# A change to a kernel

A Trainium2 kernel in raw Bass. Each change is traced through the code before it is run; then its result is given, and at the end why.

## The inputs

From the reference program:

~~~python
D_MODEL = 1024
BATCH = 1
SEQ = 512
DEPTH = 1
D_MIX = D_MODEL
ATT_HEADS = 8
ATT_HEAD_DIM = 64
ATT_WIDTH = ATT_HEADS * ATT_HEAD_DIM
DILATED_PATTERNS = ((128, 1), (512, 4), (2048, 16))
Q_BLOCK = 128
ROPE_THETA = 10000.0
GLA_HEADS = 4
GLA_KEY_DIM = 64
GLA_VAL_DIM = 128
GLA_KEY_WIDTH = GLA_HEADS * GLA_KEY_DIM
GLA_VAL_WIDTH = GLA_HEADS * GLA_VAL_DIM
GLA_GATE_RANK = 16
GLA_GATE_NORMALIZER = 16.0
GLA_CHUNK = 64
IN_SPLITS = (ATT_WIDTH, ATT_WIDTH, ATT_WIDTH, GLA_KEY_WIDTH, GLA_KEY_WIDTH,
             GLA_VAL_WIDTH, GLA_VAL_WIDTH, GLA_GATE_RANK)
D_IN = sum(IN_SPLITS)
N_EXPERTS = 32
TOP_K = 4
D_FF = D_MODEL
SWIGLU_LIMIT = 7.0
SWIGLU_ALPHA = 1.702
MOE_BLOCK = 128
NORM_EPS = 1e-6
N_MOD = 6
CHUNK = 64
D_MIX_2 = D_MODEL
D_POOL = D_MIX_2 // 2
POOL_WINDOWS = (2, 4, 8, 16)
N_POOL_GROUPS = len(POOL_WINDOWS)
POOL_GROUP = D_POOL // N_POOL_GROUPS
D_RWKV = D_MIX_2 - D_POOL
RWKV_HEAD = 64
N_RWKV_HEADS = D_RWKV // RWKV_HEAD
DECAY_LORA = 64
def setup_inputs(seed=0):
    out = dict(first_inputs(seed))
    for name, value in second_inputs(seed + 1).items():
        if name != "x":
            out[name + "_2"] = value
    return out
def setup_inputs(seed=0):
    import zlib
    import numpy as np
    out = dict(_drawn_inputs(seed))
    spreads = {}
    factors = {'b_gate_up': 6.79,
     'b_down': 8.0,
     'g_post_ffn': 3.218,
     'pool_scale_2': 3.828,
     'a0_2': 3.377,
     'k_k_2': 7.205,
     'k_a_2': 2.739,
     'gn_gain_2': 3.206,
     'gn_bias_2': 7.855}
    for name, (base, spread) in spreads.items():
        noise = np.random.default_rng([zlib.crc32(name.encode()), seed]).standard_normal(out[name].shape)
        drawn = base * np.exp(spread * noise) if base else spread * noise
        out[name] = __import__('jax').numpy.asarray(drawn.astype(out[name].dtype))
    for name, factor in factors.items():
        out[name] = (out[name] * factor).astype(out[name].dtype)
    return out
~~~

## The kernel

This version passes the check below. Parts that the changes do not touch are left out, as marked.

~~~python
from contextlib import ExitStack
import numpy as np
import concourse.bass as bass
from concourse import mybir
F32 = mybir.dt.float32
F32R = mybir.dt.float32r
I32 = mybir.dt.int32
U32 = mybir.dt.uint32
ALU = mybir.AluOpType
ACT = mybir.ActivationFunctionType
AX = mybir.AxisListType
P = 128
S = 512
NT = S // P
D = 1024
KT = D // P
HA, DA = 8, 64
HG, DK, DV = 4, 64, 128
RANK = 16
D_IN = 3 * HA * DA + 2 * HG * DK + 2 * HG * DV + RANK
QA, KA, VA = 0, 512, 1024
QG, KG, VG, RG, LR = 1536, 1792, 2048, 2560, 3072
NE, TOPK = 32, 4
SLOTS = 32
QUARTERS = 4
EXTRA = (S * TOPK) // (SLOTS + 1)
NBLK = NE + EXTRA
PLACES = -(-S // SLOTS)
CODES = NE * PLACES
LINE = 32
ENDS = 2 * P
# ... lines 32 to 38 stand in the diff
AHEAD = 4
PART = CHUNK // QUARTERS
GLU = PART // 2
GN_EPS = 64e-5
EPS = 1e-6
LIMIT, ALPHA = 7.0, 1.702
GLU_MAX = float(ALPHA * LIMIT / (1.0 + np.exp(-ALPHA * LIMIT)))
CH = 64
D_IN2 = 3200
NF2 = D_IN2 // P
LOG_DECAY = float(np.exp(-0.5))
WINDOWS = (2, 4, 8, 16)
MU0, W00, A00, KK0, KA0, RK0, GG0, GB0, PS0 = 0, 13, 17, 21, 25, 29, 33, 37, 41
NCOL = 45
NCOL1 = 4 * KT
BLOCK, ONES, CUM, SUF, BEFORE, CAUSAL = range(6)
IDENT = 6
# ... lines 56 to 112 left out
    pos = np.arange(16)
# ... lines 114 to 117 left out
        self.sem, self.n = sem, 0
# ... lines 119 to 128 left out
        self.sb = lambda n, s, dt=F32, at=None: (at or ctx).enter_context(nc.sbuf_tensor(n, s, dt))
        self.sem = lambda n: ctx.enter_context(nc.semaphore(n))
# ... lines 131 to 139 left out
        def sem(name):
            own.append(self.nc.alloc_semaphore(name))
            return own[-1]
# ... lines 143 to 145 left out
        return self.pp[n // 2][:, (n % 2) * 512:(n % 2) * 512 + 512]
def flat(ap):
    return ap.rearrange("p a b -> p (a b)")
def persistent(k):
    k.ident = k.sb("ident", [P, P])
    k.eps = k.sb("eps", [P, LINE])
    k.dest = k.sb("dest", [P, NT, TOPK], I32)
    k.gates = k.sb("gates", [P, NT, TOPK])
    k.gate_e = k.sb("gate_e", [P, NT, NE])
def routing(k, scope):
    k.top = k.sb("top", [P, NT, 8], at=scope)
    k.onehot = k.sb("onehot", [P, NT, TOPK, NE], at=scope)
    k.slots = k.sb("slots", [P, CODES], I32, at=scope)
    k.lane = k.sb("unit_lane", [P, P], at=scope)
    k.place = k.sb("place", [P, NT, TOPK], at=scope)
    k.inside = k.sb("inside", [P, NT, TOPK], at=scope)
# ... lines 162 to 168 stand in the diff
    nc, d = k.nc, k.d
    k.sq = k.sb("sq", [P, NSQ - 1, P], at=front)
# ... lines 171 to 177 stand in the diff
    scratch = flat(k.x[:])
    by_tile = lambda n: scratch[:, n * NT * KW:(n + 1) * NT * KW].rearrange("p (t n) -> p t n", t=NT)
    la, k.kl, tmp = by_tile(0), by_tile(1), scratch[:, 2 * NT * KW:3 * NT * KW]
    lrT, w_lr = tmp[0:32, 0:S], tmp[0:32, S:S + KW]
    cross = scratch[:, 3 * NT * KW:4 * NT * KW].rearrange("p (a h n) -> p a h n", a=2, n=DA // 2)
    WB = 512
    HEAD = D // WB
    ROWS = 4 * D // WB
    WM = 256
    NIN = D_IN // WM
    WIDE = D_IN - (NIN - 1) * WM
    SLICES = (0, 1, 2, 3, NIN - 1, 6, 7, 8, 9, 4, 5, 10)
    LR_AT, LAST = SLICES.index(NIN - 1), NIN - 1
# ... lines 191 to 197 stand in the diff
        acc = sb("mod_acc", [P, 2, WB])
        gain = sb("gain", [P, D])
        table = sb("rope_table", [P, NT, 2, 2, DA // 2])
        col = sb("col_1", [P, NCOL1])
        ccol = sb("ccol", [P, 3, KT])
        s_col = sb("scale_col", [P, KT])
        b_col = sb("shift_col", [P, KT])
        b_row = (k.slots[0:1, :].bitcast(F32), k.onehot[0:1].rearrange("p t c e -> p (t c e)"))
        sumsq = sb("sumsq", [P, NT])
        rstd = sb("rstd", [P, NT])
        squares = lambda t: normed(t)
        normed = lambda t: k.proj[:, t, D:2 * D]
        turned = lambda q: k.proj[:, q // 2, D_IN - D + q % 2 * S:D_IN - D + (q % 2 + 1) * S]
        silu_c = ccol[:, 1, :]
        c_in = col[:, 0:KT]
        b_shift = lambda half: col[:, KT + 4 * half:KT + 4 * half + 4]
# ... lines 214 to 272 left out
        first = lambda j: SLICES[j] * WM
# ... lines 274 to 288 left out
        def weights(n):
            kind, j, part = items[n]
            if n in (3, 4):
                return k.proj[:, 2 * n - 6:2 * n - 4, 0:2 * WB].rearrange("p t (k n) -> p t k n", k=2)
# ... lines 293 to 297 left out
        def rows_of(n, q):
            return weights(n)[:, q // 2, q % 2, :] if n in (3, 4) else weights(n)[:, q, :]
# ... lines 300 to 303 left out
        with nc.Block() as block:
            @block.sync
            def _(sp):
                sp.dma_start(col[:], d["cols_1"]).then_inc(col_in, 16)
                sp.dma_start(k.x[:], d["x"].rearrange("(t p) n -> p t n", p=P)).then_inc(x_in, 16)
                for n, (kind, j, part) in enumerate(items):
# ... lines 310 to 323 left out
                    if kind == "in":
                        w = w_in[:, :, first(j):first(j) + width(j)]
# ... lines 326 to 328 left out
                    if n in (3, 4):
                        for t in range(2):
                            sp.dma_start(weights(n)[:, t], w[:, 2 * t:2 * t + 2, :]).then_inc(stage_in[place(n)], 16)
                        continue
                    sp.dma_start(weights(n), w).then_inc(stage_in[place(n)], 16)
            @block.scalar
            def _(act):
# ... lines 336 to 349 left out
                def mod_copy(b):
                    act.wait_ge(mod_ps, b + 1)
                    act.activation(flat(k.mod[:])[:, b * WB:(b + 1) * WB], k.bank(0), ACT.Copy
                                   ).then_inc(mod_done, 1)
                def shift_copy(half):
                    act.wait_ge(shift_done, 2 * half + 2)
                    act.activation(b_row[half], k.bank(shift_bank[half])[0:1, :], ACT.Copy
                                   ).then_inc(shift_copied, 1)
                def modulate(half):
# ... lines 359 to 362 left out
                    for q in range(4 * half, 4 * half + 4):
                        act.wait_ge(h_ready, q + 1)
                        act.activation(hT[:, 0, q, :], turned(q), ACT.Copy).then_inc(hT_high, 1)
                def high(j):
# ... lines 367 to 370 left out
                    act.activation(of_slice(w_hi, j), weights(n), ACT.Copy).then_inc(w_high, 1)
                def turned_copy(n):
                    t, part = n // 2, n % 2
                    act.wait_ge(turn_ps, n + 1)
                    act.activation(k.proj[:, t, part * S:(part + 1) * S], k.bank(turn_bank[n]), ACT.Copy
                                   ).then_inc(qkT_ready, 1)
                def decayed_copy(t):
                    act.wait_ge(qkdT_ps, t + 1)
                    act.activation(k.proj[:, t, QG:QG + 2 * KW], k.bank(decayed_bank[t]), ACT.Copy
                                   ).then_inc(qkdT_ready, 1)
                def beside(j, t):
                    if (j, t) == (5, 3):
                        act.wait_ge(lr_ps, 1)
                        act.wait_ge(w_lr_in, 16)
                        act.activation(lrT[0:RANK, :], k.bank(2)[0:RANK, :], ACT.Copy).then_inc(lr_ready, 1)
# ... lines 386 to 422 left out
                for t in range(NT):
                    for half in range(2):
                        act.wait_ge(x_turned, 2 * t + half + 1)
                        out = k.proj[:, 2 * half:2 * half + 2, D_IN - D:].rearrange("p a (b s) -> p a b s", b=2)
                        act.activation(out[:, :, :, t * P:(t + 1) * P],
                                       k.bank(4 + 2 * (t % 2) + half).rearrange("p (a b n) -> p a b n", a=2, b=2),
                                       ACT.Copy).then_inc(xT_ready, 1)
# ... lines 430 to 435 left out
                for j in range(NIN):
                    if 2 <= j < 2 + ROWS:
                        mod_copy(j - 2)
                    for t in range(NT):
                        act.wait_ge(proj_ps, j * NT + t + 1)
                        kind = ACT.Silu if first(j) + WM > RG else ACT.Copy
                        out = k.proj[:, t, first(j):first(j) + width(j)]
                        if width(j) > WM:
                            act.activation(out[:, WM:], k.bank(4 + t)[:, WM:width(j)], ACT.Copy)
# ... lines 445 to 456 left out
            def _(pe):
# ... lines 458 to 486 left out
                def project(j, qs=range(KT)):
# ... lines 488 to 490 left out
                    for t in range(NT):
# ... lines 492 to 494 left out
                        for q in qs:
                            if j == 0 and t == 0:
                                pe.wait_ge(hT_ready, q + 1)
                            for a, b in ((0, hi), (0, lo), (1, hi)):
                                mm = pe.matmul(k.bank(4 + t)[:, 0:w], hT[:, a, q, tt], b[:, q, :],
# ... lines 500 to 504 left out
                def turn(n):
                    t, part = n // 2, n % 2
                    for q in range(4):
                        at = part * S + q * P
                        mm = pe.transpose(k.bank(turn_bank[n])[:, q * P:(q + 1) * P], k.proj[:, t, at:at + P],
                                          k.ident[:])
                    mm.then_inc(turn_ps, 1)
                def turn_decayed(t):
                    for q in range(4):
                        at = QG + q * P
                        mm = pe.transpose(k.bank(decayed_bank[t])[:, q * P:(q + 1) * P], k.proj[:, t, at:at + P],
                                          k.ident[:])
                    mm.then_inc(qkdT_ps, 1)
                def beside(j, t):
                    if (j, t) == (5, 3):
                        for n in range(NT):
                            mm = pe.transpose(k.bank(2)[0:RANK, n * P:(n + 1) * P], k.proj[:, n, LR:LR + RANK],
# ... lines 522 to 611 left out
            def _(dve):
# ... lines 613 to 621 left out
                def products(n, a, first):
                    kind, j, part = items[n]
                    arrived(dve, n)
                    for q in range(KT // 2):
                        w = rows_of(n, q)
                        c = silu_c[:, KT // 2 * part + q:KT // 2 * part + q + 1]
                        for side in range(2):
                            at = slice(side * WB // 2, (side + 1) * WB // 2)
                            if part == 0 and q == 0 and first is None:
                                ins = dve.tensor_scalar(a[:, at], w[:, at], c, None, ALU.mult)
                            else:
                                before = first if part == 0 and q == 0 else a
# ... lines 634 to 651 left out
                def low(j):
                    n = items.index(("in", j, 0))
                    dve.wait_ge(w_high, j + 1)
                    dve.tensor_tensor(of_slice(w_lo, j), weights(n), of_slice(w_hi, j).bitcast(F32), ALU.subtract
# ... lines 656 to 666 left out
                def turned_low(half):
                    for q in range(4 * half, 4 * half + 4):
                        dve.wait_ge(hT_high, q + 1)
                        dve.tensor_tensor(hT[:, 1, q, :], turned(q), hT[:, 0, q, :].bitcast(F32), ALU.subtract
# ... lines 671 to 686 left out
                def rotate(t):
                    dve.wait_ge(proj_done, 3 * NT + t + 1)
                    x = k.proj[:, t, 0:2 * S].rearrange("p (h two n) -> p h two n", two=2, n=DA // 2)
# ... lines 690 to 700 left out
                for j in range(2, NIN):
# ... lines 702 to 720 left out
                    if j == 10:
# ... lines 722 to 726 left out
                        part = k.proj[:, :, QG:QG + KW]
# ... lines 728 to 730 left out
                    if j == 11:
                        rotate(3)
                        part = k.proj[:, :, KG:KG + KW]
# ... lines 734 to 742 left out
def mixers(k, front):
    nc, d = k.nc, k.d
    KW, VW = HG * DK, HG * DV
    NCH = S // CH
    pairs = [(i, m) for i in reversed(range(NT)) for m in range(HA // 2)]
    NP = len(pairs)
    PER = HA // 2
    halves = [slice(0, DA), slice(DA, P)]
    FORM_AT = (0, 3, 7, 11)
    OUT_AT = tuple(n + 1 for n in FORM_AT)
    by_vector = lambda p: pairs[p][0] < NT // 2
    copied = [0, 0]
    copy_of = []
    for p in range(NP):
        copied[by_vector(p)] += 1
        copy_of.append((by_vector(p), copied[by_vector(p)]))
# ... lines 759 to 765 stand in the diff
        sem = k.stage_semaphores(ctx)
        scores = sb("scores", [P, 2, S])
        probs = sb("probs", [P, 2, S])
        probsT = sb("probsT", [P, 2, 2, S])
        negmax = sb("negmax", [P, 2 * NP])
        rowsum = sb("rowsum", [P, 2 * NP])
        inv = sb("inv", [P, 2 * NP])
        att = sb("gla_att", [P, HG, P])
        state = sb("gla_state", [P, NCH, 2, DV])
        square = sb("gla_square", [P, 2, VW])
        g_gla = sb("g_gla", [P, DV])
        zeros = flat(k.catT[:, KT // 2:KT // 2 + 2, :])
        by_pair = lambda ap: ap.rearrange("p (a n) -> p a n", a=PER)
        by_head = lambda ap: ap.rearrange("p (h n) -> p h n", h=HG)
        gain_in = sem("g_gla_in")
        zeros_set = sem("zeros_set")
# ... lines 782 to 798 left out
        o_summed = sem("o_summed")
        o_gated = sem("o_gated")
        def copy_probs(eng, p):
            n = (pairs[p][0] + 1) * P
            eng.wait_ge(probsT_ps, 2 * p + 2)
            if p >= 2:
                eng.wait_ge(pv_done, p - 1)
            out = probsT[:, p % 2, :, 0:n]
            src = k.pp[1][:, :].rearrange("p (a n) -> p a n", a=2)[:, :, 0:n]
            if by_vector(p):
                eng.tensor_copy(out, src).then_inc(probsT_ready[1], 1)
            else:
                eng.activation(out, src, ACT.Copy).then_inc(probsT_ready[0], 1)
        def wait_copied(eng, p):
            own, n = copy_of[p]
            eng.wait_ge(probsT_ready[own], n)
        with nc.Block() as block:
# ... lines 816 to 822 stand in the diff
                sp.wait_ge(zeros_out, 16)
            @block.tensor
            def _(pe):
                def score(p):
                    i, m = pairs[p]
                    n = (i + 1) * P
                    if p:
                        pe.wait_ge(scores_masked, 2 * p)
                    for two in range(2):
                        pe.matmul(k.bank(two)[:, 0:n], k.proj[halves[two], i, QA + m * P:QA + (m + 1) * P],
                                  k.proj[halves[two], 0:i + 1, KA + m * P:KA + (m + 1) * P],
                                  start=True, stop=True).then_inc(scores_ps, 1)
                def turn_probs(p):
                    i, m = pairs[p]
                    if p:
                        wait_copied(pe, p - 1)
                    for two in range(2):
# ... lines 840 to 844 left out
                def values(p):
# ... lines 846 to 849 left out
                    for j in range(i + 1):
                        for two in range(2):
                            h = 2 * m + two
                            mm = pe.matmul(k.bank(4 + p // PER % 2)[halves[two], m * P:(m + 1) * P],
                                           k.proj[:, j, VA + h * DA:VA + (h + 1) * DA],
# ... lines 855 to 869 left out
                def form(t):
# ... lines 871 to 875 left out
                    for h in range(HG):
                        r = halves[h % 2]
                        at = h // 2 * P
                        pe.matmul(k.bank(6 + h % 2)[:, at:at + P], k.proj[r, t, KG + at:KG + at + P],
                                  k.proj[r, t, QG + at:QG + at + P], start=True, stop=True)
                    for h in range(HG):
                        for c in range(2):
                            at = 2 * P + h // 2 * DV
                            mm = pe.matmul(k.bank(6 + c)[halves[h % 2], at:at + DV],
                                           k.kl[halves[c], t, h * DK:(h + 1) * DK],
                                           k.proj[halves[c], t, VG + h * DV:VG + (h + 1) * DV],
                                           start=True, stop=True)
                    mm.then_inc(form_ps, 1)
                def outputs(t):
# ... lines 890 to 892 left out
                    for h in range(HG):
                        pe.matmul(out(h), att[:, h, :], k.proj[:, t, VG + h * DV:VG + (h + 1) * DV],
                                  start=(h < 2), stop=True, skip_group_check=True)
                    for h in range(HG):
                        r = halves[h % 2]
                        for c in range(2):
                            at = QG + h // 2 * P + c * CH
                            mm = pe.matmul(out(h)[halves[c], :], k.proj[r, t, at:at + CH],
# ... lines 901 to 915 left out
            def _(act):
# ... lines 917 to 931 left out
                def copy_inverse(g):
                    i = pairs[g * PER][0]
                    act.wait_ge(inv_ps, g + 1)
                    act.activation(k.catT[:, 0:PER, i * P:(i + 1) * P], by_pair(k.bank(6)), ACT.Copy
# ... lines 936 to 947 left out
            def _(dve):
# ... lines 949 to 969 left out
                def gate_gain(t):
                    r = by_head(k.proj[:, t, RG:RG + VW])
# ... lines 972 to 993 left out
                def gate(t):
# ... lines 995 to 997 left out
                    dve.tensor_tensor(split(k.cat[:, t, :]), o, split(k.proj[:, t, RG:RG + VW]), ALU.mult
# ... lines 999 to 1029 left out
def stage_router(k, front):
    nc, d = k.nc, k.d
    with ExitStack() as ctx:
        sb = lambda n, s, dt=F32: k.sb(n, s, dt, at=ctx)
        sem = k.stage_semaphores(ctx)
# ... lines 1035 to 1069 left out
        y_ps = sem("y_ps")
# ... lines 1071 to 1077 left out
        h2T_ready = sem("h2T_ready")
        logits_ps = sem("logits_ps")
        chosen_ready = sem("chosen_ready")
        rank_ps = sem("rank_ps")
        total_ps = sem("total_ps")
        onehots_ready = sem("onehots_ready")
        slots_ps = sem("slots_ps")
        plan_ready = sem("plan_ready")
        plan_ps = sem("plan_ps")
        rank_bank = lambda t: k.bank((1, 3)[t % 2])
        total_bank = k.bank(4)
        with nc.Block() as block:
            @block.sync
            def _(sp):
                sp.dma_start(k.x[:], d["x"].rearrange("(t p) n -> p t n", p=P)).then_inc(x_in, 16)
                sp.dma_start(w_router[:], d["router_w"].rearrange("(k p) n -> p k n", p=P)).then_inc(const_in, 16)
                sp.dma_start(b_router[:], row(d["router_b"][0:1, :])).then_inc(const_in, 16)
# ... lines 1095 to 1103 stand in the diff
                    sp.dma_start(d["h2"][t * P:(t + 1) * P, :], h2[:, t, :]).then_inc(h2_out, 16)
                sp.wait_ge(h2_out, 16 * NT)
                sp.wait_ge(gate2_out, 16)
                sp.wait_ge(x_out, 16 * NT)
            @block.tensor
            def _(pe):
                ident = k.ident[:]
                ones_sq = k.sq[:, ONES, :]
                def turn_cat(t):
                    pe.wait_ge(cat_ready, t + 1)
                    if t >= 2:
                        pe.wait_ge(catT_ready, t - 1)
                    for q in range(KT // 2):
                        mm = pe.transpose(k.bank(t % 2)[:, q * P:(q + 1) * P], k.cat[:, t, q * P:(q + 1) * P], ident)
                    mm.then_inc(cat_ps, 1)
                def project(t, half, parts=(0, 1)):
                    if t >= 2 and half == 0:
# ... lines 1121 to 1123 left out
                    for n in parts:
                        for q in range(half * KT // 2, (half + 1) * KT // 2):
                            mm = pe.matmul(k.pp[1 + t % 2][:, n * 512:(n + 1) * 512],
                                           turned[:, q, t * P:(t + 1) * P],
                                           k.w_out[:, q, n * 512:(n + 1) * 512],
                                           start=(q == 0), stop=(q == KT - 1))
                    if half and parts[-1] == 1:
                        mm.then_inc(y_ps, 1)
# ... lines 1132 to 1163 left out
                pe.wait_ge(k.w_out_in, 16)
# ... lines 1165 to 1207 left out
            def _(act):
# ... lines 1209 to 1211 left out
                def evac(bank0, ps, ready, t):
                    for part in range(2):
                        act.wait_ge(ps, 2 * t + part + 1)
                        act.activation(turned[:, 4 * part:4 * part + 4, t * P:(t + 1) * P],
                                       k.bank(bank0 + part).rearrange("p (a b) -> p a b", b=P),
                                       ACT.Copy).then_inc(ready, 1)
                def y_norm(t):
                    act.wait_ge(y_ps, t + 1)
# ... lines 1220 to 1229 left out
                def cat_copy(t):
                    act.wait_ge(cat_ps, t + 1)
                    act.activation(turned[:, KT // 2:, t * P:(t + 1) * P],
                                   k.bank(t % 2).rearrange("p (a b) -> p a b", b=P), ACT.Copy).then_inc(catT_ready, 1)
# ... lines 1234 to 1338 left out
                dve.tensor_scalar(unit_lane[:], insides, col[:, 0:1], None, ALU.is_equal)
                chain(dve.tensor_scalar(col[:, 3:4], col[:, 3:4], float(PLACES - 1), None, ALU.min))
                dve.scalar_tensor_tensor(col[:, 1:2], col[:, 0:1], float(PLACES), col[:, 3:4], ALU.mult, ALU.add
                                         ).then_inc(plan_ready, 1)
                dve.tensor_scalar(k.table[:, ENDS:ENDS + NE], cnt[0:1, 1, :], -1.0, None, ALU.add)
                dve.tensor_copy(k.table[:, TABLE - 1:TABLE], cnt[0:1, 1, NE - 1:NE])
                dve.tensor_scalar(k.table[:, TABLE - 2:TABLE - 1], cnt[0:1, 1, NE - 1:NE], -1.0, None, ALU.add)
                dve.wait_ge(slots_ps, NT)
                dve.tensor_scalar(k.slots[:], k.bank(2)[:, 0:CODES], float(QUARTERS), token[:, NT:NT + 1], ALU.mult,
                                  ALU.add)
                dve.wait_ge(plan_ps, 1)
                dve.tensor_copy(k.lane[:], k.bank(5)[:, 2 * P:3 * P])
                dve.tensor_copy(k.table[:, 0:2 * P], k.bank(5)[0:1, 0:2 * P])
BY_DVE = slice(0, 2 * PART)
BY_ACT = slice(2 * PART, 3 * PART)
def stage_experts(k):
    nc, d = k.nc, k.d
# ... lines 1356 to 1362 stand in the diff
        pick = sb("pick", [P, P], F32R)
        slot = sb("slot", [P, LINE], I32)
        landing = sb("rows_landing", [P, D // QUARTERS])
        rows = sb("rows", [P, D // QUARTERS])
        rowsT = sb("rowsT", [P, 2, P])
        lin = k.bank(1)[:, 0:GLU]
        glu = sb("glu", [P, GLU])
        hT = sb("hiddenT", [P, 2, P])
        y = sb("y_rows", [P, D // QUARTERS])
        leaving = sb("rows_leaving", [P, D // QUARTERS])
        gsum = sb("gsum", [P, LINE])
        raw_bias = ring[:, RING - 1, 0:PART]
        hidden = glu
        raw_in = k.raw_in
        bias_in = sem("bias_in")
        bias_set = sem("bias_set")
# ... lines 1379 to 1388 left out
        rows_free = sem("rows_free")
        rows_moved = sem("rows_moved")
        rows_ps = sem("rows_ps")
        rowsT_ready = sem("rowsT_ready")
        chunk_in = sem("chunk_in")
        dve_filled = sem("dve_filled")
        act_filled = sem("act_filled")
        chunk_done = sem("chunk_done")
        lin_ready = sem("lin_ready")
        glu_ready = sem("glu_ready")
        hidden_ready = sem("hidden_ready")
        turned_ps = sem("hidden_turned_ps")
        hT_ready = sem("hiddenT_ready")
        y_read = sem("expert_y_read")
        y_due = sem("expert_y_due")
        y_free = sem("expert_y_free")
# ... lines 1405 to 1411 stand in the diff
            return eng.value_load(k.table[0:1, TABLE - 1:TABLE], min_val=NE, max_val=NBLK)
        def expert_on(eng, i):
            return eng.value_load(k.table[0:1, bass.ds(i, 1)], min_val=0, max_val=NE - 1)
        def after(eng, sem, n):
# ... lines 1416 to 1427 stand in the diff
        def store_of(n):
            return d["expert_rows"][bass.ds(n, SLOTS), :].rearrange("r (c n) -> c r n", c=QUARTERS)
        with nc.Block() as block:
            @block.sync
            def _(sp):
                up = lambda e, q: d["w_gate_up"][(e * KT + q) * P:(e * KT + q + 1) * P, :]
                down = lambda e, m: d["w_down"][(e * 4 + m) * P:(e * 4 + m + 1) * P, :]
                def free(c, last):
                    if c < KT:
                        sp.wait_ge(chunk_done, last * CHUNKS + (c + 1))
                    else:
                        sp.wait_ge(chunk_done, last * CHUNKS + (CHUNKS + c + 1))
                def arrived(m):
                    sp.wait_ge(raw_in[m % STAGED], 16 * (m // STAGED + 1))
                    sp.sem_inc(chunk_in, 1)
                for c in range(QUARTERS):
# ... lines 1444 to 1446 left out
                for m in range(EARLY - AHEAD):
                    arrived(m)
                for m in range(EARLY, NE * CHUNKS):
                    e, c = m // CHUNKS, m % CHUNKS
                    old = m - STAGED
# ... lines 1452 to 1456 left out
                    sp.dma_start(staging[:, m % STAGED * CHUNK:(m % STAGED + 1) * CHUNK],
                                 up(e, c) if c < KT else down(e, c - KT)).then_inc(raw_in[m % STAGED], 16)
# ... lines 1459 to 1513 left out
            def _(pe):
# ... lines 1515 to 1522 left out
                def add_bias(i):
                    pe.wait_ge(pick_ready, i + 1)
                    first = not (isinstance(i, int) and i == 0)
                    if first:
                        pe.wait_ge(lin_ready, i)
                        pe.wait_ge(glu_ready, i)
                    for part in range(2):
                        mm = pe.matmul(k.bank(0), pick[:], bias[:, part, :], start=first and part == 0,
                                       stop=not first and part == 1, skip_group_check=True)
                    mm.then_inc(pick_used, 1)
                def up(i, e, qs=range(KT)):
                    first = isinstance(i, int) and i == 0
                    for q in qs:
# ... lines 1536 to 1539 left out
                        for c in range(QUARTERS):
                            w = ring[:, q % RING, (c - 1) * PART:c * PART] if c else staged(i, e, q, 0, PART)
                            mm = pe.matmul(k.bank(0)[c * SLOTS:(c + 1) * SLOTS, :], rowsT[:, q % 2, row], w,
                                           start=first and q == 0, stop=not first and q == KT - 1,
                                           skip_group_check=True)
                        mm.then_inc(chunk_done, 1)
# ... lines 1546 to 1551 left out
                def down(n, i, e):
                    for m in range(4):
                        if m == 0:
                            pe.wait_ge(hT_ready, n + 1)
                            after(pe, y_read, n)
                        filled(pe, i, KT + m)
                        for b in range(2):
                            for c in range(QUARTERS):
                                w = (ring[:, (KT + m) % RING, (c - 1) * PART + b * GLU:(c - 1) * PART + (b + 1) * GLU] if c
                                     else staged(i, e, KT + m, b * GLU, GLU))
                                mm = pe.matmul(k.bank(4)[c * SLOTS:(c + 1) * SLOTS, 0:GLU],
                                               hT[:, b, m * SLOTS:(m + 1) * SLOTS], w,
                                               start=(m == 0 and b == 0), stop=(m == 3 and b == 1))
                        mm.then_inc(chunk_done, 1)
                turn_rows(0, y)
                up(0, 0, range(0, KT // 2))
                turn_rows(1)
                up(0, 0, range(KT // 2, KT))
                pe.wait_ge(bias_ready, 1)
# ... lines 1571 to 1577 stand in the diff
                with pe.Fori(1, units) as i:
                    up(i, expert_on(pe, i))
                    down(i - 1, i, expert_on(pe, i - 1))
                    turn_hidden(i)
                    turn_rows(i + 2)
                    add_bias(i + 1)
                end = pe.value_load(k.table[0:1, TABLE - 2:TABLE - 1], min_val=NE - 1, max_val=NBLK - 1)
                pe.wait_ge(chunk_done, units * CHUNKS)
                pe.sem_inc(chunk_done, KT)
                down(end, units, NE - 1)
            @block.scalar
            def _(act):
                units = units_on(act)
                def fill(i, e, pos):
                    act.wait_ge(chunk_in, e * CHUNKS + (pos + 1))
                    after(act, chunk_done, i * CHUNKS + (pos - RING + 1))
                    act.activation(ring[:, pos % RING, BY_ACT], staged(i, e, pos, 3 * PART, PART), ACT.Copy
                                   ).then_inc(act_filled, 1)
# ... lines 1596 to 1598 left out
                    act.activation(glu[:], k.bank(0)[:, 0:GLU], ACT.Silu, scale=ALPHA).then_inc(glu_ready, 1)
                def hidden_turned(i):
                    act.wait_ge(turned_ps, i + 1)
                    act.wait_ge(chunk_done, i * CHUNKS + CHUNKS)
                    act.activation(hT[:].rearrange("p b n -> p (b n)"), k.bank(2)[:, 0:2 * P], ACT.Copy,
                                   scale=1.0 / ALPHA).then_inc(hT_ready, 1)
                def rows_turned(i, done):
                    act.wait_ge(rows_ps, i + 1)
                    after(act, chunk_done, done)
                    act.activation(rowsT[:].rearrange("p b n -> p (b n)"), k.bank(6)[:, 0:2 * P], ACT.Copy
                                   ).then_inc(rowsT_ready, 1)
                def read_y(n, done):
                    act.wait_ge(chunk_done, done)
                    act.wait_ge(y_free, n + 1)
                    act.activation(y[:], k.bank(4)[:, 0:GLU], ACT.Copy).then_inc(y_read, 1)
                rows_turned(0, 0)
                for pos in range(RING - 1):
# ... lines 1616 to 1633 stand in the diff
                hidden_turned(0)
                with act.Fori(1, units) as i:
                    e = expert_on(act, i)
                    for pos in range(AHEAD_FILLED, KT):
                        fill(i, e, pos)
                    e_before = expert_on(act, i - 1)
                    for pos in range(KT, CHUNKS):
                        fill(i, e_before, pos)
                    gate(i)
                    rows_turned(i + 1, i * CHUNKS + KT)
                    e_next = expert_on(act, i + 1)
                    for pos in range(AHEAD_FILLED):
                        fill(i + 1, e_next, pos)
                    read_y(i - 1, i * CHUNKS + CHUNKS)
                    hidden_turned(i)
                act.wait_ge(act_filled, units * CHUNKS + AHEAD_FILLED)
                act.sem_inc(act_filled, KT - AHEAD_FILLED)
                for pos in range(KT, CHUNKS):
                    fill(units, NE - 1, pos)
# ... lines 1653 to 1657 left out
            def _(dve):
                chain = k.dve_chain.on(dve)
                units = units_on(dve)
                def fill(i, e, pos):
                    dve.wait_ge(chunk_in, e * CHUNKS + (pos + 1))
                    after(dve, chunk_done, i * CHUNKS + (pos - RING + 1))
                    dve.tensor_copy(ring[:, pos % RING, BY_DVE], staged(i, e, pos, PART, 2 * PART)
                                    ).then_inc(dve_filled, 1)
                def linear(i):
                    dve.wait_ge(chunk_done, i * CHUNKS + KT)
                    if isinstance(i, int):
# ... lines 1669 to 1673 left out
                def finish_hidden(i):
                    dve.wait_ge(glu_ready, i + 1)
                    dve.wait_ge(lin_ready, i + 1)
                    dve.scalar_tensor_tensor(hidden[:], glu[:], GLU_MAX, lin, ALU.min, ALU.mult
                                             ).then_inc(hidden_ready, 1)
                def pick_expert(i):
                    after(dve, pick_used, i)
                    dve.tensor_scalar(pick[:], quarter[:], k.lane[:, bass.ds(i, 1)], None, ALU.mult
                                      ).then_inc(pick_ready, 1)
                for pos in range(RING - 1):
                    fill(0, 0, pos)
                dve.wait_ge(bias_in, 64)
                dve.tensor_scalar(raw_bias[:, GLU:], raw_bias[:, GLU:], 1.0, None, ALU.add).then_inc(bias_set, 1)
                dve.wait_ge(quarter_in, 16)
                pick_expert(0)
                dve.wait_ge(bias_high, 1)
# ... lines 1690 to 1709 stand in the diff
                    e = expert_on(dve, i)
                    for pos in range(AHEAD_FILLED, KT):
                        fill(i, e, pos)
                        if pos == AHEAD_FILLED + 1:
                            pick_expert(i + 1)
                    e_before = expert_on(dve, i - 1)
                    for pos in range(KT, CHUNKS - 1):
                        fill(i, e_before, pos)
                    linear(i)
                    fill(i, e_before, CHUNKS - 1)
                    finish_hidden(i)
                    e_next = expert_on(dve, i + 1)
                    for pos in range(AHEAD_FILLED):
                        fill(i + 1, e_next, pos)
                dve.wait_ge(dve_filled, units * CHUNKS + AHEAD_FILLED)
                dve.sem_inc(dve_filled, KT - AHEAD_FILLED)
                for pos in range(KT, CHUNKS):
                    fill(units, NE - 1, pos)
# ... lines 1728 to 1732 left out
                scratch = staging[:, spare % STAGED * CHUNK:spare % STAGED * CHUNK + choices * NE]
                starts = scratch.rearrange("p (a e) -> p a e", e=NE)
                first = gsum[:, 0:choices]
                dve.wait_ge(chunk_done, units * CHUNKS)
                chain(dve.tensor_tensor(starts, onehot, k.base[:].unsqueeze(1).broadcast_to([P, choices, NE]),
                                        ALU.mult))
                chain(dve.tensor_reduce(first, starts, AX.X, ALU.add))
                chain(dve.tensor_tensor(first, first, flat(k.place[:]), ALU.add))
                chain(dve.scalar_tensor_tensor(flat(k.dest[:]), first, float(SLOTS), flat(k.inside[:]), ALU.mult,
# ... lines 1742 to 1766 left out
def stage_second(k):
# ... lines 1768 to 1787 left out
    at = lambda f, size: spent[:, f * (S + 1):f * (S + 1) + size]
# ... lines 1789 to 1793 left out
    with ExitStack() as ctx:
        sb = lambda n, s, dt=F32: k.sb(n, s, dt, at=ctx)
        sem = k.stage_semaphores(ctx)
        hT = sb("h3T", [P, 2, KT, S], F32R)
# ... lines 1798 to 1871 left out
        with nc.Block() as block:
# ... lines 1873 to 1906 left out
            def _(pe):
# ... lines 1908 to 1957 left out
                for n in range(NF2):
# ... lines 1959 to 1992 left out
                    for q in range(KT):
                        for a, w, b in ((0, w_hi, 0), (1, w_hi, 1), (2, w_lo, 0)):
                            mm = pe.matmul(k.bank(n % 4), w[:, n % NW, q, :], hT[:, b, q, :],
# ... lines 1996 to 1998 left out
            def _(act):
# ... lines 2000 to 2012 left out
                def h_high(t):
                    for part in range(2):
                        act.wait_ge(h_ps, 2 * t + part + 1)
                        act.activation(hT[:, 0, 4 * part:4 * part + 4, t * P:(t + 1) * P],
                                       k.bank(6 + part).rearrange("p (a b) -> p a b", b=P),
                                       ACT.Copy).then_inc(hT_high, 1)
                def high(n):
# ... lines 2020 to 2022 left out
                    act.activation(w_hi[:, n % NW], stage[:, n % 3], ACT.Copy).then_inc(w_high, 1)
# ... lines 2024 to 2026 left out
                for m in range(2 * NT):
                    act.activation(diag[:, m, :], k.ident[:], ACT.Copy,
                                   scale=k.gates[:, m // 2, m % 2:m % 2 + 1]).then_inc(diag_ready, 1)
                    if m == 1:
                        act.wait_ge(gateT_ps, 1)
                        act.activation(gateT, k.bank(4)[0:3 * NE, :], ACT.Copy).then_inc(gateT_ready, 1)
                        act.wait_ge(b_in, 48)
                        act.activation(b_split, b_down, ACT.Copy).then_inc(b_high, 1)
# ... lines 2035 to 2044 left out
                for n, f in enumerate(tiles):
# ... lines 2046 to 2049 left out
                    act.activation(out, k.bank(n % 4), ACT.Silu if f >= G_B or G_A <= f < G_A + 4
                                   else ACT.Copy).then_inc(z_ready, 1)
# ... lines 2052 to 2085 left out
                    if n in POOL_AT:
                        g = POOL_AT.index(n)
                        act.wait_ge(side_ps, POOL + g + 1)
                        act.activation(k.y_pool[:, g, :], side_bank(POOL + g), ACT.Copy,
                                       scale=k.cols[:, PS0 + g:PS0 + g + 1]).then_inc(pool_scaled, 1)
                    if n == V_TURN_AT:
                        act.wait_ge(kk_normed, 4)
                        for t in range(NT):
                            act.wait_ge(side_ps, VTURN + t + 1)
                            act.activation(k.v_tok[:, t, :], side_bank(VTURN + t), ACT.Copy).then_inc(v_copied, 1)
# ... lines 2096 to 2130 left out
            def _(dve):
# ... lines 2132 to 2155 left out
                def h_low(t):
                    for part in range(2):
                        dve.wait_ge(hT_high, 2 * t + part + 1)
                        own = (slice(4 * part, 4 * part + 4), slice(t * P, (t + 1) * P))
                        dve.tensor_tensor(hT[:, 1, own[0], own[1]],
                                          k.bank(6 + part).rearrange("p (a b) -> p a b", b=P),
                                          hT[:, 0, own[0], own[1]].bitcast(F32), ALU.subtract
# ... lines 2163 to 2272 left out
def stage_rwkv(k):
# ... lines 2274 to 2277 left out
    with ExitStack() as ctx:
        sb = lambda n, s, dt=F32: k.sb(n, s, dt, at=ctx)
        sem = k.stage_semaphores(ctx)
# ... lines 2281 to 2295 left out
        at = lambda f: spent[:, f * (S + 1):f * (S + 1) + 4 * S]
# ... lines 2297 to 2313 left out
        chunk = lambda c: slice(c * CH, (c + 1) * CH)
        kappa_of = lambda rows, j, c: k.kappa[rows, j, chunk(c)]
        rho_of = lambda rows, j, c: k.rho[rows, j, chunk(c)]
        beta_of = lambda rows, j, c: k.beta[rows, j, chunk(c)]
# ... lines 2318 to 2360 left out
        y_ps = sem("rwkv_y_ps")
# ... lines 2362 to 2378 left out
        with nc.Block() as block:
# ... lines 2380 to 2392 left out
            def _(pe):
# ... lines 2394 to 2549 left out
                for c in range(NCH):
# ... lines 2551 to 2557 left out
                    by_state(1, c, rho_of).then_inc(y_ps, 1)
# ... lines 2559 to 2595 left out
            def _(act):
                chain = k.act_chain.on(act)
                for t in range(NT):
                    act.wait_ge(prod_ps, 8 * t + 3)
                    act.activation(by_parity(mT[:, t]), two_banks(2), ACT.Copy).then_inc(act_read, 1)
                    act.wait_ge(prod_ps, 8 * t + 6)
                    act.activation(beta_tok[:, t, :], k.bank(2), ACT.Copy)
                    act.activation(kappa_tok[:, t, :], k.bank(3), ACT.Copy).then_inc(act_read, 1)
                    act.wait_ge(prod_ps, 8 * t + 7)
                    act.activation(known[:, t, 0], two_banks(2, 0), ACT.Copy)
                    act.activation(known[:, t, 1], two_banks(2, 1), ACT.Copy).then_inc(act_read, 1)
                    act.wait_ge(prod_ps, 8 * t + 8)
                    act.activation(y_v[:, t, :], k.bank(6), ACT.Copy).then_inc(act_read, 1)
                def copy_solveT(s, t):
                    act.wait_ge(solveT_ps, NT * s + t + 1)
                    act.activation(solveT[:, t].rearrange("p m a n -> p (m a n)"), k.bank(2 * t), ACT.Copy).then_inc(solveT_ready, 1)
                for t in range(NT):
                    copy_solveT(0, t)
                for s in range(NL):
                    for t in range(NT):
                        act.wait_ge(p_ps, NT * s + t + 1)
                        act.activation(p[:, t], two_banks(t), ACT.Copy).then_inc(p_ready, 1)
# ... lines 2618 to 2622 left out
                for t in range(NT):
                    act.wait_ge(solved_ps, t + 1)
                    act.activation(half_of(solved[:, t], 0), by_pair(k.bank(2 * t)).rearrange("p a k two n -> p a k (two n)"),
                                   ACT.Copy).then_inc(solved_low, 1)
                for t in range(NT):
                    act.wait_ge(out_ps, t + 1)
                    act.activation(out_w[:, t], by_head(k.pp[t][:, :])[:, 1], ACT.Copy).then_inc(out_w_ready, 1)
                for t in range(NT):
                    act.wait_ge(w_ps, t + 1)
                    act.activation(k.alpha[:, 2 * t:2 * t + 2].rearrange("p c j n -> p j c n"),
                                   k.bank(2 * t).rearrange("p (j c n) -> p j c n", j=4, c=2), ACT.Copy).then_inc(w_copied, 1)
                for t in range(NT):
# ... lines 2635 to 2640 left out
                    act.activation(yb[:, :, tokens(t)], by_tile(k.bank((0, 0, 6, 7)[t])), ACT.Copy
# ... lines 2642 to 2648 left out
            def _(dve):
# ... lines 2650 to 2732 left out
                for c in range(NCH):
# ... lines 2734 to 2742 left out
                    dve.wait_ge(y_ps, c + 1)
# ... lines 2744 to 2769 left out
def build(nc, dram):
    with ExitStack() as ctx:
        k = Core(nc, ctx, dram)
        persistent(k)
        with ExitStack() as routed:
            routing(k, routed)
            with ExitStack() as weights:
                early_weights(k, weights)
                with ExitStack() as front:
                    stage_front(k, front)
                    mixers(k, front)
                    stage_router(k, front)
# ... lines 2782 to 2794 left out
def kernel(**inputs):
# ... lines 2796 to 2798 left out
    arrays = {
# ... lines 2800 to 2802 left out
        "w_gate_up": a["w_gate_up"][0].reshape(NE, KT, P, QUARTERS, GLU, 2).transpose(
            0, 1, 2, 3, 5, 4).reshape(NE * KT * P, CHUNK),
        "w_down": a["w_down"][0].reshape(NE, 4, 2, P, QUARTERS, GLU).transpose(0, 1, 3, 4, 2, 5).reshape(
            NE * 4 * P, CHUNK),
# ... lines 2807 to 2817 left out
    for n in ("w_mod", "w_in", "w_out", "router_w", "b_down", "w_in_2", "pool_w_2", "w_up_2", "a_up_2",
# ... lines 2819 to 2837 left out
~~~

## The check

Each version is built for the chip and then run in the instruction-level simulator with its race detector on. The run must end, and the outputs must be finite and agree with the reference within bounds. A version can fail by a data race, a semaphore race, a deadlock, NaN or inf, wrong values, a read of memory that it has not written, or a refusal by the build. The simulator fills memory that was never written with NaN and refuses most reads of bytes that still belong to an earlier tile. The race detector takes semaphore waits and drains, with what follows from them, as order. Queue order serves between TensorE's matmuls and transposes, except in the row-tile case below; on another engine it does not order a compute instruction's write after an earlier compute instruction's read, whatever the distance. It also counts as data races, when nothing orders them, two engines on one PSUM bank and 32-partition quadrant, reads included; two matmuls from different row tiles of one tiling mode into one bank and quadrant; and two Pool instructions in which different Q7 cores both read or both write the same 16 partitions, the cores being counted from each operand's start partition. A wait on an engine's compute instruction covers its earlier compute instructions. Most reads of SBUF or PSUM bytes last written under another tensor's name are refused, padding included.

## Change 1, to the kernel above

~~~diff
--- before.py
+++ after.py
@@ -32,7 +32,8 @@
 TABLE = ENDS + NE + LINE
 CHUNK = 2048
 CHUNKS = 12
-EARLY = 6
+EARLY = 10
+UNDER_PROJ = 6
 STAGED = 23
 RING = 3
 AHEAD_FILLED = RING - 1
@@ -162,7 +163,12 @@
     k.base = k.sb("base", [P, NE], at=scope)
     k.table = k.sb("table", [1, TABLE], I32, at=scope)
 def early_weights(k, weights):
-    k.early = k.sb("early", [P, NT * D_IN], at=weights)
+    start = k.nc.sbuf_base
+    k.sb("first_places", [P, NT * D_IN + KT * D], at=weights)
+    k.staging = k.nc.alloc_sbuf_tensor_at("staging", [P, STAGED * CHUNK], F32, offset=start)
+    k.early = k.staging[:, 0:NT * D_IN + KT * D]
+    k.under_w_out = start + 4 * NT * D_IN
+    k.w_out = k.early[:, NT * D_IN:].rearrange("p (k n) -> p k n", k=KT)
     k.raw_in = [k.sem(f"raw_in{m}") for m in range(STAGED)]
     k.early_slab = lambda m: k.early[:, m * CHUNK:(m + 1) * CHUNK]
 def stage_front(k, front):
@@ -171,7 +177,7 @@
     k.x = k.sb("x", [P, NT, D], at=front)
     k.gate2 = k.sb("gate2", [P, D], at=front)
     k.mod = k.sb("mod", [P, 4, D], at=front)
-    k.proj = k.early[:].rearrange("p (t n) -> p t n", t=NT)
+    k.proj = k.early[:, 0:NT * D_IN].rearrange("p (t n) -> p t n", t=NT)
     k.log_count = k.sb("log_count", [P, NT, S], at=front)
     k.decay = k.sb("decay", [P, 2, NCH], at=front)
     KW = HG * DK
@@ -191,7 +197,7 @@
     with ExitStack() as ctx:
         sb = lambda n, s, dt=F32: k.sb(n, s, dt, at=ctx)
         sem = k.stage_semaphores(ctx)
-        hT = sb("hT", [P, 2, KT, S], F32R)
+        hT = nc.alloc_sbuf_tensor_at("hT", [P, 2, KT, S], F32R, offset=k.under_w_out)
         stage = sb("stage", [P, 3, KT * WIDE])
         w_hi = sb("w_in_hi", [P, 2, KT * WIDE], F32R)
         w_lo = sb("w_in_lo", [P, 2, KT * WIDE], F32R)
@@ -759,7 +765,6 @@
     k.cat = k.sb("cat", [P, NT, VW], at=front)
     k.catT = k.sb("catT", [P, KT, S], at=front)
     k.o_sums = k.sb("o_sums", [P, NT * HG], at=front)
-    k.w_out = k.sb("w_out", [P, KT, D], at=front)
     k.w_out_in = k.sem("w_out_in")
     with ExitStack() as ctx:
         sb = lambda n, s, dt=F32: k.sb(n, s, dt, at=ctx)
@@ -816,7 +821,7 @@
             @block.sync
             def _(sp):
                 sp.dma_start(g_gla[:], row(d["g_gla"][0:1, :])).then_inc(gain_in, 16)
-                sp.dma_start(k.w_out[:], d["w_out"].rearrange("(k p) n -> p k n", p=P)).then_inc(k.w_out_in, 16)
+                sp.dma_start(k.w_out, d["w_out"].rearrange("(k p) n -> p k n", p=P)).then_inc(k.w_out_in, 16)
                 sp.wait_ge(zeros_set, 1)
                 sp.dma_start(d["expert_rows"].rearrange("(b p) n -> p b n", p=SLOTS)[:, NE:, :],
                              zeros[0:SLOTS, :].unsqueeze(1).broadcast_to([SLOTS, EXTRA, D])).then_inc(zeros_out, 16)
@@ -1095,9 +1100,17 @@
                 sp.dma_start(count[:], d["count"]).then_inc(const_in, 16)
                 sp.dma_start(token[:], d["token"]).then_inc(const_in, 16)
                 sp.dma_start(d["gate2"], k.gate2[0:1, :]).then_inc(gate2_out, 16)
-                for m in range(EARLY):
-                    sp.dma_start(k.early_slab(m), d["w_gate_up"][m * P:(m + 1) * P, :]).then_inc(k.raw_in[m], 16)
-                for t in range(NT):
+                def early_chunk(m):
+                    chunk = (d["w_gate_up"][m * P:(m + 1) * P, :] if m < KT
+                             else d["w_down"][(m - KT) * P:(m - KT + 1) * P, :])
+                    sp.dma_start(k.early_slab(m), chunk).then_inc(k.raw_in[m], 16)
+                for m in range(UNDER_PROJ):
+                    early_chunk(m)
+                for t in range(NT):
+                    if t == NT - 1:
+                        sp.wait_ge(y_ps, NT)
+                        for m in range(UNDER_PROJ, EARLY):
+                            early_chunk(m)
                     sp.wait_ge(x_ready, t + 1)
                     sp.dma_start(d["x_mixed"][t * P:(t + 1) * P, :], k.x[:, t, :]).then_inc(x_out, 16)
                     sp.wait_ge(h2_ready, t + 1)
@@ -1356,7 +1369,8 @@
     with ExitStack() as ctx:
         sb = lambda n, s, dt=F32: k.sb(n, s, dt, at=ctx)
         sem = k.stage_semaphores(ctx)
-        staging = sb("staging", [P, STAGED * CHUNK])
+        sb("places", [P, STAGED * CHUNK])
+        staging = k.staging
         ring = sb("ring", [P, RING, CHUNK - PART])
         bias = sb("bias", [P, 2, PART], F32R)
         quarter = sb("quarter", [P, P])
@@ -1405,7 +1419,6 @@
         y_seen = sem("expert_y_seen")
         y_out = sem("expert_y_out")
         last_out = sem("expert_last_out")
-        settled = sem("early_settled")
         gate_diff = sem("gate_diff")
         gate_exp = sem("gate_exp")
         def units_on(eng):
@@ -1416,12 +1429,8 @@
             if not isinstance(n, int) or n > 0:
                 eng.wait_ge(sem, n)
         def staged(i, e, c, first, size):
-            if isinstance(i, int) and i == 0 and c < EARLY:
-                return k.early_slab(c)[:, first:first + size]
             at = (e * CHUNKS + c) % STAGED * CHUNK + first
             return staging[:, bass.ds(at, size)]
-        def own_slot(m):
-            return staging[:, m * CHUNK:(m + 1) * CHUNK]
         def filled(eng, i, pos):
             eng.wait_ge(act_filled, i * CHUNKS + (pos + 1))
             eng.wait_ge(dve_filled, i * CHUNKS + (pos + 1))
@@ -1571,7 +1580,6 @@
                 add_bias(0)
                 pe.wait_ge(chunk_done, KT)
                 pe.sem_inc(chunk_done, CHUNKS - KT)
-                pe.wait_ge(settled, EARLY)
                 turn_hidden(0)
                 turn_rows(2)
                 add_bias(1)
@@ -1616,18 +1624,12 @@
                     fill(0, 0, pos)
                 act.wait_ge(bias_set, 1)
                 act.activation(bias[:, 0, :], raw_bias, ACT.Copy).then_inc(bias_high, 1)
-                for pos in range(RING - 1, 6):
+                for pos in range(RING - 1, KT):
                     fill(0, 0, pos)
-                for m in (1, 3, 5):
-                    act.wait_ge(chunk_done, m + 1)
-                    act.activation(own_slot(m), k.early_slab(m), ACT.Copy).then_inc(settled, 1)
-                fill(0, 0, 6)
-                fill(0, 0, 7)
                 act.wait_ge(act_filled, KT)
                 act.sem_inc(act_filled, CHUNKS - KT)
                 gate(0)
                 rows_turned(1, KT)
-                act.wait_ge(settled, EARLY)
                 e_next = expert_on(act, 1)
                 for pos in range(AHEAD_FILLED):
                     fill(1, e_next, pos)
@@ -1690,20 +1692,14 @@
                 dve.tensor_tensor(bias[:, 1, :], raw_bias, bias[:, 0, :].bitcast(F32), ALU.subtract
                                   ).then_inc(bias_ready, 1)
                 dve.wait_ge(bias_ready, 1)
-                for pos in range(RING - 1, 6):
+                for pos in range(RING - 1, KT):
                     fill(0, 0, pos)
-                for m in (0, 2, 4):
-                    dve.wait_ge(chunk_done, m + 1)
-                    dve.tensor_copy(own_slot(m), k.early_slab(m)).then_inc(settled, 1)
-                fill(0, 0, 6)
-                fill(0, 0, 7)
                 pick_expert(1)
                 dve.wait_ge(dve_filled, KT)
                 dve.sem_inc(dve_filled, CHUNKS - KT)
                 linear(0)
                 finish_hidden(0)
                 e_next = expert_on(dve, 1)
-                dve.wait_ge(settled, EARLY)
                 for pos in range(AHEAD_FILLED):
                     fill(1, e_next, pos)
                 with dve.Fori(1, units) as i:
~~~

### Trace

1. The hunks, in order.
 a. `EARLY` goes from 6 to 10, and `UNDER_PROJ = 6` is new.
 b. `early_weights`: "first_places" reserves `NT*D_IN + KT*D` floats. "staging" is laid at `start`, and `k.early`, `k.w_out` and `k.under_w_out` are derived from it.
 c. `k.proj` becomes a slice of that view.
 d. `hT` of the front stage is laid at `k.under_w_out`.
 e. The separate "w_out" tensor in `mixers` goes.
 f. The w_out DMA writes the view.
 g. Router, SP: chunks 0..5 are loaded at once, and 6..9 after `y_ps` reaches NT.
 h. Experts: "places" reserves, and `staging = k.staging`.
 i. `settled`, `own_slot` and the early branch of `staged` go.
 j. PE, ACT and DVE lose the settling copies and the waits on `settled`. Fills run straight from 2 to 7.

2. Sizes. D_IN = 1536 + 512 + 1024 + 16 = 3088, so `NT*D_IN` = 12352 floats and `KT*D` = 8192, in all 20544. `hT` is 2*8*512 = 8192 floats per partition, exactly the w_out part. Six slabs are 12288 floats, inside proj's 12352. Slab 6 is 12288..14336, across the boundary into w_out. Slab 9 ends at 20480, within 20544.

3. Space. "early" grows by 8192 floats. The front stage loses an 8192-float `hT`, and mixers and router lose an 8192-float "w_out". Every phase is level. In the experts stage "places" has the same 47104 floats (188416 bytes) as the old "staging".

4. Does "places" land on `start`? The old early (49408 bytes) plus the old staging (188416) is 237824 bytes. That exceeds the 224 KiB (229376 bytes) that the Trainium skill's SBUF page gives as active per partition. So the `weights` scope had to be closed before the experts allocate, and "places" can start where "first_places" did. The call of `stage_experts` in `build` is left out, as is the meaning of `sbuf_base`. Tensor sizes printed before it (512, 128, 64, 2048, 1280 bytes and the like) are multiples of 32, so no rounding gap appears from them. The sum supports the placement without proving it.

5. Names. Which bytes are read under another name? proj, w_out, slabs and experts chunks are all views of "staging". `hT` is written and read under "hT" in the front stage. Its bytes are then written by `sp.dma_start(k.w_out, ...)` under "staging", and `pe.wait_ge(k.w_out_in, 16)` stands before the matmuls. x, mod and the others lie above the 20544 floats and are written and read under their own names. Slots 10..22 cover those bytes only in the experts, where each slot is loaded by DMA before it is read. The name question closes.

6. Operand forms. `k.w_out[:, q, n*512:(n+1)*512]` and `k.proj[halves[two], 0:i+1, ...]` take partitions from dim 0 with one row of "staging" as step, and later dims stay inside the row. That meets the Trainium skill's rule in the SBUF page that partitions come from dim 0 alone. The output of no instruction changes memory kind.

7. `hT` against the w_out DMA. The last readers of `hT` are front-stage matmuls, in `project`. The DMA is early in the mixers' block, with no wait before it there. What orders them? The first `score(0)` reads k.proj with no wait shown on the front's producers, and mixers' tensors already reuse bytes of the front's closed `ctx`. The block boundary therefore carries that order for engines, and PE's reads of `hT` fall on the earlier side of it.

8. Router, chunks 0..5. They overwrite proj, whose last printed uses are in mixers, as before. Slab 6 also takes proj floats 12288..12352, the end of tile 3, columns 3024..3087 (the end of RG plus LR). Those are read by `gate` and the front's low-rank transposes, both before the router.

9. Router, chunks 6..9 against w_out reads. At t = 3 SP does `sp.wait_ge(y_ps, NT)`. `mm.then_inc(y_ps, 1)` fires when `half and parts[-1] == 1`, the last matmul of a tile. ACT's `y_norm(t)` waits `y_ps >= t + 1`, so each tile gives one increment, and 4 means the fourth tile's last matmul has ended. The skill's TensorE page says matmuls start and complete in program order, so all earlier reads of w_out are over. The exact call order of `project` is left out, but any tile's last part must precede its y_norm.

10. Could that wait deadlock? PE's projections would have to wait on something SP does later: x_mixed or h2 stores of tile 3. `x_ready` 4 itself follows y of tile 3, so SP was going to wait for it anyway. SP's constant loads precede the loop. For t = 0, 1, 2 the stores run before it. No cycle appears.

11. Contents. m = 6, 7 give `w_gate_up[m*P:...]`, which equals `up(0, 6)` and `up(0, 7)`. m = 8, 9 give `w_down[0:P]` and `[P:2P]`, equal to `down(0, 0)` and `down(0, 1)`. Each goes to slot m, as `staged` expects: (0*12 + c) % 23 = c.

12. Experts, SP. `arrived(m)` runs for m = 0..5, then the loop starts at m = 10. With AHEAD = 4 the next arrival due is 6, as formerly 2 at m = 6. The lines that do it, after `old = m - STAGED`, are left out. For m = 10..22 old is negative, so nothing is overwritten. At m = 23 old = 0, which frees on `chunk_done` of the expert's last unit. Each `raw_in[m]` for 0..9 has one increment of 16 from the router, and the next use of slot 6 is m = 29.

13. Are slots 10..22 free at experts start? They overlap w_out's last 64 floats, x and other front tensors. The SP of the router waits `h2_out`, `gate2_out` and `x_out`, and compute ends with its block. In-flight slabs 6..9 touch other slots only.

14. Removed copies: who needed them? A second unit of expert 0 reads slots 0..5 as `staging`. Those bytes now carry that name from the DMA. Down chunks 8, 9 likewise.

15. Removed waits on `settled`. ACT and DVE `fill(1, e, 0)` and `(1, e, 1)` wait `chunk_done` 12 + pos - 2 = 10, 11. PE reaches 8 by matmuls and 12 only by `sem_inc` after `pe.wait_ge(chunk_done, KT)`. So ring slots 0 and 1, last read at chunks 6 and 7, are free. PE's direct read of `staged(..., 0, PART)` comes after `filled`, which follows the fills' wait on `chunk_in`, itself after `raw_in`.

16. Fills 2..7 in the first unit: pos 2 needs no chunk_done (value 0, skipped), pos 7 needs 5. Ring slot 2 also holds raw_bias. DVE waits `bias_high` (ACT's read done) and `bias_ready` (its own read done) before pos 2. ACT writes columns 1024..1535, outside raw_bias. PE consumes chunk by chunk, so the fills progress.

17. The remaining order after PE's removed wait: `turn_hidden(0)` reads `hidden`, produced by `finish_hidden(0)`, which increments `hidden_ready`. `turn_rows(2)` follows `rows_turned(1, KT)`, which ACT issues after its settling copies, so `settled` never covered it. `add_bias(1)` waits `pick_ready`, `lin_ready` and `glu_ready`. `pick_expert(1)` waits `pick_used` 1, which `add_bias(0)` gives without needing DVE further. No loop of waits.

18. Weighing. No fault is found in the printed lines. The riskiest new access is the DMA of chunks 6..9 over w_out while the router runs, closed by `sp.wait_ge(y_ps, NT)`. What remains uncertain is the left-out router scratch that might share w_out's bytes and the value of `sbuf_base`. The forecast is a pass.

Verdict before the run: it passes the check (chance of passing: 84 in 100).

### Result

The version passed the check. It also gave the right result on a Trainium2 chip.

## Why change 1 passed

A near version read memory that it had not written, or went out of bounds:

~~~text
RuntimeError: Attempt to read data for sbuf tensor staging (id: 77) accessed memory that's potentially conflicting with
  - early (line 130, 
~~~

From that version to this one:

~~~diff
--- before.py
+++ after.py
@@ -165,5 +165,7 @@
 def early_weights(k, weights):
     start = k.nc.sbuf_base
-    k.early = k.sb("early", [P, NT * D_IN + KT * D], at=weights)
+    k.sb("first_places", [P, NT * D_IN + KT * D], at=weights)
+    k.staging = k.nc.alloc_sbuf_tensor_at("staging", [P, STAGED * CHUNK], F32, offset=start)
+    k.early = k.staging[:, 0:NT * D_IN + KT * D]
     k.under_w_out = start + 4 * NT * D_IN
     k.w_out = k.early[:, NT * D_IN:].rearrange("p (k n) -> p k n", k=KT)
@@ -1368,5 +1370,6 @@
         sb = lambda n, s, dt=F32: k.sb(n, s, dt, at=ctx)
         sem = k.stage_semaphores(ctx)
-        staging = sb("staging", [P, STAGED * CHUNK])
+        sb("places", [P, STAGED * CHUNK])
+        staging = k.staging
         ring = sb("ring", [P, RING, CHUNK - PART])
         bias = sb("bias", [P, 2, PART], F32R)
~~~

The change could most easily have broken at the name under which the early chunks are read. The router's `early_chunk(m)` writes chunks 0 to 9 through `k.early_slab(m)`, and the experts read them through `staged`, now always `staging[:, bass.ds(at, size)]`, since the `k.early_slab(c)` branch is gone. Two lines keep this right: `k.early = k.staging[:, 0:NT * D_IN + KT * D]`, so the DMA writes under the name "staging", and `staging = k.staging`, so the experts read that same tensor.

The near version had `k.early = k.sb("early", ...)` and a second tensor `staging = sb("staging", [P, STAGED * CHUNK])`. Its run was refused on a read of "staging" that conflicts with "early": bytes last written under one name, read under another. The rule comes from the check's text and the message. The lines between the versions change this naming, with "first_places" and "places" left to reserve the space.

The second risk is loading chunks 6 to 9 over w_out. `sp.wait_ge(y_ps, NT)` holds them until the last projection matmul, and matmuls complete in program order (TensorE page). A version without that wait: not run.

The trace in hindsight. Step 5 decided it: proj, w_out, slabs and expert chunks all carry the name "staging". Step 9 closed the other risk.

Step 13 holds of slots 10 to 22 taken together. Slot 10 starts at 10*2048 = 20480 and the view ends at 20544, so only slot 10 overlaps those 64 floats; slots 11 to 22 start at 22528 or later.

Steps 4, 9 and 12 rested partly on left-out lines: the call of `stage_experts` in `build`, the order of `project` calls, and the `arrived` lines after `old = m - STAGED`. The pass settles in the simulator the placement at `start` and router scratch sharing w_out's bytes; the reported correct chip run shows right results there.

To carry over. When a prefetch is made to land where a later stage reads without a copy, check that the write and the read use one tensor name, and that the DMA waits for the last reader of the bytes it overwrites.
